# A change to a kernel

A Trainium2 kernel in raw Bass. Each change is traced through the code before it is run; then its result is given, and at the end why.

## The inputs

From the reference program:

~~~python
D_MODEL = 1024
BATCH = 1
SEQ = 512
DEPTH = 4
N_MIXERS = 3
EXPAND = 2
D_INNER = EXPAND * D_MODEL
POOL_WINDOWS = (2, 4, 8, 16)
N_POOL_GROUPS = len(POOL_WINDOWS)
POOL_GROUP = D_INNER // N_POOL_GROUPS
CONV_WIDTH = 3
N_HEADS = 16
QK_NOPE_DIM = 128
QK_ROPE_DIM = 64
V_HEAD_DIM = D_INNER // N_HEADS
Q_LORA_RANK = 384
KV_LORA_RANK = 256
MLA_IN_DIM = Q_LORA_RANK + KV_LORA_RANK + QK_ROPE_DIM + D_INNER
ATTN_SCALE = (QK_NOPE_DIM + QK_ROPE_DIM) ** -0.5
ROPE_BASE = 10000.0
Q_BLOCK = 128
NORM_EPS = 1e-6
MAX_POS_OFFSET = 1024
N_POOL = (DEPTH + 2) // 3
N_CONV = (DEPTH + 1) // 3
N_MLA = DEPTH // 3
DEPTH_2 = 1
HEAD_DIM = 64
SWA_HEADS = 4
SWA_KV_HEADS = 2
SWA_WINDOW = 128
SWA_BLOCK = 128
MOBA_HEADS = 4
MOBA_BLOCK = 256
MOBA_TOPK = 3
MOBA_QCHUNK = 64
DN_HEADS = 4
DN_HEAD_DIM = 128
DN_CONV = 4
DN_CHUNK = 64
D_FF = 2816
FFN_CONV = 3
NEG_INF = -1e30
SWA_Q = SWA_HEADS * HEAD_DIM
SWA_KV = SWA_KV_HEADS * HEAD_DIM
MOBA_W = MOBA_HEADS * HEAD_DIM
def setup_inputs(seed=0):
    out = dict(first_inputs(seed))
    for name, value in second_inputs(seed + 1).items():
        if name != "x":
            out[name + "_2"] = value
    return out
def setup_inputs(seed=0):
    import zlib
    import numpy as np
    out = dict(_drawn_inputs(seed))
    spreads = {}
    factors = {'mla_norm': 8.0,
     'mla_q_norm': 8.0,
     'mla_kv_norm': 8.0,
     'swa_sinks_2': 64.0,
     'ffn_conv_b_2': 3.436}
    for name, (base, spread) in spreads.items():
        noise = np.random.default_rng([zlib.crc32(name.encode()), seed]).standard_normal(out[name].shape)
        drawn = base * np.exp(spread * noise) if base else spread * noise
        out[name] = __import__('jax').numpy.asarray(drawn.astype(out[name].dtype))
    for name, factor in factors.items():
        out[name] = (out[name] * factor).astype(out[name].dtype)
    return out
~~~

## The kernel

This version passes the check below. Parts that the changes do not touch are left out, as marked.

~~~python
import concourse.bass as bass
import concourse.mybir as mybir
from contextlib import ExitStack
F32 = mybir.dt.float32
F32R = mybir.dt.float32r
I32 = mybir.dt.int32
ALU = mybir.AluOpType
ACT = mybir.ActivationFunctionType
AX = mybir.AxisListType
P = 128
S = 512
D = 1024
DI = 2048
DT = D // P
IT = DI // P
# ... lines 16 to 33 left out
RING = 4
BANKS = 4
PHASES = ("pool0", "conv", "mla", "pool1", "mixer", "ffn")
PARAMS = {}
# ... lines 38 to 46 left out
CONSTS = {}
_at = 0
for _name, _n in (("ident", P), ("swap", P), ("causal", P), ("poolfix", 4 * PAD), ("freq", 2), ("phase", 2),
                  ("eps", 1), ("eps2", 1)):
    CONSTS[_name] = _at
    _at += _n
NCONSTS = _at
# ... lines 54 to 93 left out
        self.made = 0
# ... lines 95 to 101 left out
OUT_ORDER = (0, 1, 2, 4, 5, 6, 7, 3)
BIASES = 8
HEADS = range(4)
CHUNKS = S // CHUNK
PAIRS = 2 * CHUNKS
EARLY_OUT = 3
SPARE_BANK = 0
LN2 = 0.6931471805599453
FIRST_Z = "z1"
LAST_Z = "z3"
RESIDUAL_ON_PE = (0, 1, 3, 5, 6)
LOG_AND_EXP = "natural_log_exp_and_others"
def mixer_steps():
    def each(*names):
# ... lines 116 to 125 stand in the diff
        dve += (each(f"e{l + 1}") if l < LEVELS - 1 else []) + each(f"xt{l}")
        act += each(f"yc{l}") + ([("fill", 2 * l - 2), ("fill", 2 * l - 1)] if l <= BIASES // 2 else [])
    pe += [("s", 0)] + each("wh") + each("wt") + each("u") + [("s", 1), ("av", 0), ("av", 1), ("o", 0), ("su", 0), ("av", 2), ("av", 3)]
    act += each("nw") + [("avc", 0), ("avc", 1), ("ex", 0), ("oc", 0), ("avc", 2), ("avc", 3), ("ex", 1)]
    dve += [("mx", 0)] + each("uc") + [("mx", 1), ("st", 0), ("rs", 0)]
    def turned(k):
        pe.append(("t", k))
        act.append(("pc", k))
    def valued(k):
        if k >= 0:
            pe.append(("pv", k))
            act.append(("mc", k))
    for c in range(1, CHUNKS):
        a, b = 2 * c, 2 * c + 1
# ... lines 140 to 162 left out
    dve += [("rs", PAIRS - 1), "scaled"] + each("on")
# ... lines 164 to 184 left out
def program(nc, x_in, stream, params_in, consts_in, consts2_in, pos_in, out, phases):
    ctx = ExitStack()
    with ctx:
        def sb(name, shape, dt=F32, on=ctx):
            return on.enter_context(nc.sbuf_tensor(name, shape, dt))
# ... lines 190 to 192 left out
        consts = sb("consts_sb", [P, NCONSTS])
        ones = sb("ones", [P, P])
        small = sb("small", [P, 16])
        gain_both = sb("gain_both", [P, DT])
        warm = sb("warm", [P, 1])
        x = sb("x_res", [P, DT, S])
        late = ExitStack()
        x_mat = sb("x_mat", [P, 4, 4, CHUNK], F32, late)
        y_mat = sb("y_mat", [P, 4, 4, CHUNK], F32, late)
        e_mat = sb("e_mat", [P, 4, 4, CHUNK], F32, late)
        eg = sb("eg", [P, 4, 4, P], F32, late)
        sb("behind_eg", [P, 4, 4, CHUNK], F32, late)
        v_tok = sb("v_tok", [P, 4, 3, P], F32, late)
        late.close()
        late = ExitStack()
# ... lines 208 to 213 stand in the diff
        pr = sb("pr", [P, 2, 2, S], F32, late)
        pt = sb("pt", [P, 2, 2, S], F32, late)
        late.close()
        xh = sb("xh", [P, DT, S], F32R)
        xl = sb("xl", [P, DT, S], F32R)
        w_stage = sb("w_stage", [P, RING, S])
        w_hi = sb("w_hi", [P, RING, S], F32R)
        w_lo = sb("w_lo", [P, RING, S], F32R)
        stat_over = ExitStack()
        bias_b = sb("bias_b", [P, 4, S], F32, stat_over)
        stat_over.close()
        stat_over = ExitStack()
        q_rope = sb("q_rope", [P, 2, S], F32R, stat_over)
        k_rope_h = sb("k_rope_h", [P, S], F32R, stat_over)
        k_rope_l = sb("k_rope_l", [P, S], F32R, stat_over)
        stat_over.close()
        rstd = sb("rstd", [P, S])
        std = sb("std", [P, S])
        sq = sb("sq", [P, 2, S])
# ... lines 233 to 237 left out
        spare = ExitStack()
        act_l = sb("act_l", [P, FT, S], F32R, spare)
        act_h = sb("act_h", [P, FT, S], F32R, spare)
        zone = ExitStack()
# ... lines 242 to 244 left out
        zone.close()
        zone = ExitStack()
# ... lines 247 to 251 left out
        zone.close()
        zone = ExitStack()
# ... lines 254 to 256 left out
        zone.close()
        spare.close()
        over = ExitStack()
# ... lines 260 to 271 left out
        zs = sb("zs", [P, IT, S], F32, over)
        lat_l = sb("lat_l", [P, 5, S], F32R, over)
        q_sin = sb("q_sin", [P, S], F32, over)
        qn = sb("qn", [P, 2, 2, S], F32, over)
        kn = sb("kn", [P, 2, 2, S], F32, over)
        qr = sb("qr", [P, 2, S], F32, over)
        sn = sb("sn", [P, S], F32, over)
        og = sb("og", [P, 2, S], F32, over)
        over.close()
        over = ExitStack()
        mixed = sb("mixed", [P, DT, S], F32, over)
        kb, decay = mixed[:, 0:4, :], mixed[:, 4:8, :]
        zc = sb("zc", [P, 4, S], F32, over)
        qf = sb("qf", [P, 4, S], F32, over)
        a_q = sb("a_q", [P, 2, S], F32, over)
        raw = sb("raw", [P, S], F32, over)
        rows = sb("rows", [P, S], F32, over)
        a_kv = sb("a_kv", [P, 2, S], F32, over)
        b_v = sb("b_v", [P, 2, S], F32, over)
        reset = sb("reset", [P, S], F32, over)
        cy = sb("cy", [P, 2, S], F32, over)
        kf = sb("kf", [P, 4, S], F32, over)
        vf = sb("vf", [P, 4, S], F32, over)
        b_q = sb("b_q", [P, 2, S], F32, over)
        b_k = sb("b_k", [P, 2, S], F32, over)
        xt = sb("xt", [P, 4, 4, CHUNK], F32, over)
        sb("behind_xt", [P, 4, 4, CHUNK], F32, over)
        squares_over = ExitStack()
        squares8 = sb("squares8", [P, 8, S], F32, squares_over)
        squares_over.close()
        vbeta = sb("vbeta", [P, 4, 4, P], F32, over)
        kdec = sb("kdec", [P, 4, 4, P], F32, over)
        state = sb("state", [P, 4, P], F32, over)
        vnew = sb("vnew", [P, S], F32, over)
        consts2 = sb("consts2_sb", [P, NCONSTS2], F32, over)
        cpad = sb("cpad", [P, 4 + S], F32, over)
        cols = sb("cols", [P, 4, 68], F32, over)
        ceg = sb("ceg", [P, 4, 4], F32, over)
        cbe = sb("cbe", [P, 4, 4], F32, over)
        ckd = sb("ckd", [P, 4, 4], F32, over)
        absy = std
        bias_a = cy.rearrange("p a (h k) -> p (a h) k", k=2 * P)
        egl = sb("egl", [P, 4, 8], F32, over)
        soft = sb("soft", [P, 2, 3, 2], F32, over)
        nega = sb("nega", [P, 1], F32, over)
        less_sinks = sb("less_sinks", [P, 4], F32, over)
        over.close()
        proj = ctx.enter_context(nc.psum_tensor("proj", [P, BANKS, S], F32))
# ... lines 320 to 378 left out
        mix_pe, mix_dve, mix_act = sem("mix_pe"), sem("mix_dve"), sem("mix_act")
        PE_STEP, DVE_STEP, ACT_STEP = (Steps(names) for names in mixer_steps())
# ... lines 381 to 384 left out
        def level(l):
            return consts2[:, l * CHUNK:l * CHUNK + CHUNK].unsqueeze(1).broadcast_to([P, 4, CHUNK])
        def head_bank(h, i):
            return (aux if i == 0 else proj)[:, h, :]
# ... lines 389 to 392 left out
        def lower_of(h):
            return compact(kb[:, h, :])
        def within_of(h):
            return compact(kf[:, h, :])
# ... lines 397 to 418 left out
        def par(name, f):
            at = f + PARAMS[name]
            return params[:, bass.ds(at, 1)]
        def con(name, n=1, at=0):
            return consts[:, CONSTS[name] + at:CONSTS[name] + at + n]
# ... lines 424 to 445 left out
        def stat(kind, qb):
            at = 4 * kind + 2 * (qb % 2)
            return small[:, at:at + 2]
# ... lines 449 to 481 left out
        def _(pool):
            pool.memset(ones[:, :], 1.0).then_inc(stage_free, RING)
            def lo(i, s, first):
                pool.wait_ge(hi_done, i * RING + (first + s + 1))
                at = (first + s) % RING
                pool.tensor_tensor(w_lo[:, at, :], w_stage[:, at, :], w_hi[:, at, :].bitcast(F32),
                                   ALU.subtract).then_inc(stage_free, 1)
# ... lines 489 to 516 left out
            for k in range(PAIRS - 1):
                w = pair_of(k)[3]
                pool.wait_ge(mix_dve, DVE_STEP["rs", k])
# ... lines 520 to 523 left out
                if k % 4 == 3 or k == PAIRS - 2:
                    blk = min(k // 4, 3)
                    pool.wait_ge(mix_act, ACT_STEP["osq", blk])
# ... lines 527 to 530 left out
        def _(pe):
# ... lines 532 to 534 left out
            def products(bank, blocks, rhs, first_wait=None, hold=False):
# ... lines 536 to 540 left out
                for b in range(blocks):
# ... lines 542 to 546 left out
                    cols = slice(b % 4 * P, b % 4 * P + P)
                    hi, lo = rhs(b)
                    pe.matmul(o, w_hi[:, slot, cols], hi, start=(b == 0), stop=False)
                    pe.matmul(o, w_hi[:, slot, cols], lo, start=False, stop=False)
                    mm = pe.matmul(o, w_lo[:, slot, cols], hi, start=False, stop=(b == blocks - 1))
# ... lines 552 to 586 left out
            def stats_with_last_square():
# ... lines 588 to 591 left out
                pe.matmul(aux[:, 0, :], ones[:, :], sq[:, (squares.n - 1) % 2, :], start=False, stop=True).then_inc(stat_done, 1)
            def residual_sums():
                def residual(j):
                    if j >= 3:
                        pe.wait_ge(residual_copied, j - 2)
                    pe.matmul(aux[:, 1 + j % 3, :], con("ident", P), x[:, RESIDUAL_ON_PE[j], :], start=True, stop=False)
                for j in range(3):
                    residual(j)
                for j, f in enumerate(RESIDUAL_ON_PE):
# ... lines 601 to 603 left out
                    pe.matmul(aux[:, 1 + j % 3, :], con("ident", P), y[:, f, :], start=False, stop=True).then_inc(residual_made, 1)
# ... lines 605 to 611 left out
            def latent_attention():
# ... lines 613 to 629 left out
                def up(stationary_blocks, latent, at=0):
# ... lines 631 to 637 left out
                    for b in range(stationary_blocks):
                        cols, k = slice((at + b) * P, (at + b + 1) * P), latent + b
                        pe.matmul(o, w_hi[:, slot, cols], lat_h[:, k, :], start=(b == 0), stop=False)
                        pe.matmul(o, w_hi[:, slot, cols], lat_l[:, k, :], start=False, stop=False)
                        mm = pe.matmul(o, w_lo[:, slot, cols], lat_h[:, k, :], start=False, stop=(b == stationary_blocks - 1))
# ... lines 643 to 685 left out
                def turn(p, qb):
                    for h in (1, 0):
                        pe.wait_ge(probs2_done if h else probs_done, 4 * p + qb + 1)
                        for kb in range(qb + 1):
                            keys = slice(kb * P, kb * P + P)
                            mm = pe.transpose(score_banks(qb, S)[:, h, keys], pr[:, qb % 2, h, keys], con("ident", P))
                    mm.then_inc(turned, 1)
                def values(p, qb):
# ... lines 694 to 700 left out
                    for h in range(2):
                        of_head = slice((2 * (p % 2) + h) * P, (2 * (p % 2) + h) * P + P)
                        for kb in range(qb + 1):
                            mm = pe.matmul(proj[:, h, qb * P:qb * P + P], v_heads[:, p // 2 % 2, kb, of_head],
                                           pt[:, qb % 2, h, kb * P:kb * P + P], start=(kb == 0), stop=(kb == qb))
                    mm.then_inc(pv_done, 1)
                def out_blocks(first, n):
                    o, slot = proj[:, tile.n % BANKS, :], unit.n % RING
                    for b in range(first, first + n):
# ... lines 710 to 713 left out
                        cols = slice(b % 4 * P, b % 4 * P + P)
                        pe.matmul(o, w_hi[:, slot, cols], act_h[:, b, :], start=(b == 0), stop=False)
                        pe.matmul(o, w_hi[:, slot, cols], act_l[:, b, :], start=False, stop=False)
                        mm = pe.matmul(o, w_lo[:, slot, cols], act_h[:, b, :], start=False, stop=(b == IT - 1))
# ... lines 718 to 763 left out
                out_blocks(4, 4)
                scores(p, 3)
                values(p, 1)
                turn(p, 2)
                out_blocks(8, 4)
                values(p, 2)
                turn(p, 3)
                out_blocks(12, 2)
                values(p, 3)
                out_blocks(14, 2)
                tile.up()
                for t in range(DT - 1):
                    products(tile.n % BANKS, IT, of_act)
            def made(ins, name):
# ... lines 778 to 785 stand in the diff
                    if turn:
                        mm = pe.transpose(o, moving(blk), con("ident", P))
                    else:
                        mm = pe.matmul(o, stationary(blk), moving(blk), start=True, stop=True)
                return mm
            def per_chunk(h, b, stationary, moving):
                for blk in range(4):
                    for r in (0, CHUNK):
                        mm = pe.matmul(compact(head_bank(h, b))[r:r + CHUNK, blk, :], stationary(blk, r), moving(blk, r),
                                       start=True, stop=True)
                return mm
            def ident_of(blk, r):
                at = CONSTS["ident"] + r
                return consts[r:r + CHUNK, at:at + CHUNK]
# ... lines 800 to 806 left out
            def delta_products():
                for h in HEADS:
                    pe.wait_ge(heads_in, 4 + 2 * (h + 1))
                    made(pe.matmul(head_bank(h, 0), ones[:, :], squares8[:, h, :], start=True, stop=True), ("ssk", h))
                tiles(5)
                for h in HEADS:
                    pe.wait_ge(heads_in, 12 + 2 * (h + 1))
                    pe.wait_ge(mix_act, ACT_STEP["sk", h])
                    made(pe.matmul(head_bank(h, 0), ones[:, :], squares8[:, 4 + h, :], start=True, stop=True), ("ssq", h))
                tiles(1)
                pe.wait_ge(mix_dve, DVE_STEP["g"])
                pe.wait_ge(mix_act, ACT_STEP["sq", 3])
                for blk in range(4):
                    mm = pe.transpose(head_bank(0, 0)[:, blk * 68:blk * 68 + 68], rows[0:68, blk * P:blk * P + P],
                                      consts[0:68, CONSTS["ident"]:CONSTS["ident"] + 68])
                made(mm, "rowt")
# ... lines 823 to 829 stand in the diff
                    pe.wait_ge(mix_dve, DVE_STEP["kb", h])
                    for r in (0, CHUNK):
                        at = CONSTS["ident"] + 32 + h
                        mm = pe.matmul(compact(head_bank(h, 0))[r:r + CHUNK, :, :],
                                       consts[0:64, at:at + 1].broadcast_to([64, CHUNK]),
                                       rows[0:64, :].rearrange("p (b r k) -> p b r k", r=2, k=CHUNK)[:, :, r // CHUNK, :],
                                       start=True, stop=True)
                    made(mm, ("bg", h))
                tiles(1)
                for h in HEADS:
                    pe.wait_ge(mix_act, ACT_STEP["edt", h])
                    made(per_block(h, 0, None, lambda blk: vf[:, h, blk * P:blk * P + P], turn=True), ("vt", h))
                tiles(1)
                for h in HEADS:
                    pe.wait_ge(mix_act, ACT_STEP["vb", h])
                    made(per_block(h, 0, None, lambda blk: kf[:, h, blk * P:blk * P + P], turn=True), ("kt", h))
                tiles(1)
                for h in HEADS:
                    pe.wait_ge(mix_act, ACT_STEP["kd", h])
                    made(per_chunk(h, 0, tokens_of(kf, h), tokens_of(kb, h)), ("g1", h))
                tiles(1)
                for h in HEADS:
                    pe.wait_ge(mix_dve, DVE_STEP["lt", h])
                    made(per_chunk(h, 0, tokens_of(kf, h), tokens_of(qf, h)), ("g2", h))
                tiles(1)
            def inverse():
                for h in HEADS:
                    pe.wait_ge(mix_dve, DVE_STEP["at", h])
# ... lines 858 to 861 left out
                for l in range(1, LEVELS):
                    for h in HEADS:
                        if l == 1:
                            pe.wait_ge(mix_act, ACT_STEP["xc", h])
                            pe.wait_ge(mix_dve, DVE_STEP["qd", h])
                        else:
                            pe.wait_ge(mix_dve, DVE_STEP[f"xt{l - 1}", h])
                        made(per_chunk(h, 1, chunk_of(e_mat, h), chunk_of(x_mat, h)), (f"y{l}", h))
                    for h in HEADS:
                        pe.wait_ge(mix_act, ACT_STEP[f"yc{l}", h])
# ... lines 872 to 876 left out
                for half in range(2):
                    for first in (0, 2):
                        pair = ((first, CHUNK * half), (first + 1, CHUNK - CHUNK * half))
                        for h, r in pair:
                            if half:
                                pe.wait_ge(mix_pe, PE_STEP["wh", first + 1])
                            else:
                                pe.wait_ge(mix_dve, DVE_STEP[f"xt{LEVELS - 1}", h])
                        for blk in range(4):
                            for h, r in pair:
                                mm = pe.matmul(head_bank(h, 0)[:, blk * P + r:blk * P + r + CHUNK],
# ... lines 888 to 891 left out
                for h in HEADS:
                    if h >= 2:
                        pe.wait_ge(mix_act, ACT_STEP["nw", h - 2])
# ... lines 895 to 899 left out
            def attend(k):
                _, qb, first, w = pair_of(k)
                tl = k // 4
                if k == 1:
                    pe.wait_ge(mix_dve, DVE_STEP["uc", 1])
                if k >= 2:
                    pe.wait_ge(mix_act, ACT_STEP["ex", k - 2])
                if k % 2 == 0 and k >= 6:
                    pe.wait_ge(mix_act, ACT_STEP["mc", k - 5])
# ... lines 909 to 914 left out
            def new_values(c):
                r = CHUNK * (c % 2)
                toks = slice(c * CHUNK, c * CHUNK + CHUNK)
                pe.wait_ge(mix_dve, DVE_STEP["st", c - 1])
# ... lines 919 to 922 left out
            def output_and_update(c, last_value):
                blk, r = c // 2, CHUNK * (c % 2)
                toks = slice(c * CHUNK, c * CHUNK + CHUNK)
                if c:
                    pe.wait_ge(mix_act, ACT_STEP["oc", c - 1] if last_value < 0 else
                               max(ACT_STEP["oc", c - 1], ACT_STEP["mc", last_value]))
# ... lines 929 to 931 left out
                    pe.wait_ge(mix_dve, DVE_STEP["vn", c])
                else:
                    pe.wait_ge(mix_dve, DVE_STEP["uc", 3])
# ... lines 935 to 945 left out
            def turn_values_in(blk):
                if blk < 2:
                    pe.wait_ge(mix_act, ACT_STEP["nw", 2 + blk])
                else:
                    pe.wait_ge(mix_act, ACT_STEP["avc", blk - 2])
                for i, v in enumerate((a_kv[:, 1, :], b_v[:, 0, :], b_v[:, 1, :])):
                    mm = pe.transpose(aux[:, 2 + blk % 2, i * P:i * P + P], v[:, blk * P:blk * P + P], con("ident", P))
                made(mm, ("av", blk))
            def turn(k):
                w = pair_of(k)[3]
                pe.wait_ge(mix_act, ACT_STEP["pc", k - 1] if k else ACT_STEP["avc", 3])
                if k < PAIRS - 1:
                    pe.wait_ge(pair_scaled, k + 1)
                else:
                    pe.wait_ge(mix_dve, DVE_STEP["scaled"])
                for t in range(2):
                    for kb_ in range(w // P):
                        mm = pe.transpose(aux[:, 2 + t, kb_ * P:kb_ * P + P],
                                          probs[:, k % 3, t, kb_ * P:kb_ * P + P], con("ident", P))
                made(mm, ("t", k))
            def values(k, outputs_read):
# ... lines 967 to 969 left out
                if among_scores(k):
                    pe.wait_ge(mix_act, max(ACT_STEP["pc", k], ACT_STEP["ex", k + 3]))
                else:
                    pe.wait_ge(mix_act, max(ACT_STEP["pc", k], ACT_STEP["oc", outputs_read]))
                    if k:
                        pe.wait_ge(mix_act, ACT_STEP["mc", k - 2 if among_scores(k - 1) else k - 1])
                for kb_ in range(w // P):
                    for t, head in enumerate(pair_heads(tl)):
                        at = 64 * t if tl < 2 else P + 64 * head
                        mm = pe.matmul(values_bank(k)[64 * t:64 * t + 64, :],
                                       v_tok[:, first // P + kb_, at // P, at % P:at % P + 64],
# ... lines 981 to 983 left out
            def output_sums(blk):
                pe.wait_ge(mix_act, ACT_STEP["osq", blk] if blk < 2 else max(ACT_STEP["osq", blk], ACT_STEP["nl", blk - 2]))
                made(pe.matmul(norm_bank(blk), ones[:, :], squares_of(blk), start=True, stop=True), ("ns", blk))
            def hybrid_mixer():
# ... lines 988 to 1006 left out
                pe.wait_ge(mix_act, max(ACT_STEP["ex", PAIRS - 2], ACT_STEP["mc", PAIRS - 5]))
                pe.wait_ge(mix_dve, DVE_STEP["vn", CHUNKS - 1])
                output_sums(0)
                output_sums(1)
                pe.wait_ge(mix_act, ACT_STEP["ex", PAIRS - 1])
# ... lines 1012 to 1026 left out
                pe.wait_ge(mix_act, ACT_STEP["nl", 2])
# ... lines 1028 to 1030 left out
            def out_products(k):
                pe.wait_ge(al_done, al.n + k + 1)
                hi, lo = of_mixed(k)
                for t in range(TOGETHER):
# ... lines 1035 to 1037 left out
                    o, slot, cols = proj[:, (tile.n + t) % BANKS, :], unit.n % RING, slice(b % 4 * P, b % 4 * P + P)
                    pe.matmul(o, w_hi[:, slot, cols], hi, start=(k == 0), stop=False)
                    pe.matmul(o, w_hi[:, slot, cols], lo, start=False, stop=False)
                    mm = pe.matmul(o, w_lo[:, slot, cols], hi, start=False, stop=(k == DT - 1))
# ... lines 1042 to 1044 left out
            def together(tiles_of, first_wait, ks):
                pe.wait_ge(taken, tile.now(TOGETHER))
                for k in range(ks):
                    first_wait(k)
                    hi, lo = tiles_of(k)
                    for t in range(TOGETHER):
# ... lines 1051 to 1053 left out
                        o, slot, cols = proj[:, (tile.n + t) % BANKS, :], unit.n % RING, slice(b % 4 * P, b % 4 * P + P)
                        pe.matmul(o, w_hi[:, slot, cols], hi, start=(k == 0), stop=False)
                        pe.matmul(o, w_hi[:, slot, cols], lo, start=False, stop=False)
                        mm = pe.matmul(o, w_lo[:, slot, cols], hi, start=False, stop=(k == ks - 1))
# ... lines 1058 to 1097 left out
        def _(act):
# ... lines 1099 to 1101 left out
            def his(n):
                for _ in range(n):
# ... lines 1104 to 1110 left out
                    act.activation(w_hi[:, u % RING, :], w_stage[:, u % RING, :], ACT.Copy).then_inc(hi_done, 1)
                    unit.up()
            def square(of, gain=1.0):
                if sqs.n > 1:
                    act.wait_ge(ssum_done, sqs.now() - 1)
                act.activation(sq[:, sqs.n % 2, :], of, ACT.Square, scale=gain).then_inc(sq_done, 1)
# ... lines 1117 to 1183 left out
            def operand(slot, wait, value):
                act.wait_ge(wait, value)
                act.activation(act_h[:, slot, :], prod[:, :], ACT.Copy).then_inc(ah_done, 1)
            def latent_attention():
# ... lines 1188 to 1206 left out
                for t in range(IT):
# ... lines 1208 to 1210 left out
                    act.activation(zs[:, t, :], zs[:, t, :], ACT.Silu).then_inc(silu_done, 1)
# ... lines 1212 to 1216 left out
                    if t == 14:
                        act.wait_ge(k_rot_done, 1)
                        act.activation(k_rope_h[:, :], k_rot[:, :], ACT.Copy).then_inc(k_rope_hi, 1)
                assert unit.n == attention_unit + 4
                v_tiles = iter([j for j, (kind, _, _) in enumerate(UP_TILES) if kind == "v"])
                def take_v(quad, blk):
                    j = next(v_tiles)
                    up_ready(act, j, attention_unit)
                    act.activation(v_heads[:, quad % 2, blk, :], up_bank(j), ACT.Copy).then_inc(v_taken, 1)
# ... lines 1226 to 1234 left out
                def copy_turned(p, qb):
# ... lines 1236 to 1239 left out
                    act.activation(pt[:, qb % 2, :, 0:w], score_banks(qb, w), ACT.Copy).then_inc(pt_done, 1)
                def rope_hi(p):
                    act.wait_ge(up_taken, 6 * p + 5)
                    for h in range(2):
                        half = slice(64 * h, 64 * h + 64)
                        act.activation(q_rope[half, h, :], qr[half, p % 2, :], ACT.Copy).then_inc(q_rope_hi, 1)
                def heads_hi(p):
                    for h in range(2):
                        act.wait_ge(og_done, 2 * p + h + 1)
                        act.activation(act_h[:, 2 * p + h, :], og[:, h, :], ACT.Copy).then_inc(ah_done, 1)
# ... lines 1250 to 1283 left out
            def hybrid_mixer():
                act.dma_start(consts2[:, :], consts2_in).then_inc(consts2_loaded, 16)
                ins, convs = Count(), Count()
                def made(i, name):
                    i.then_inc(mix_act, 1)
                    act.wait_ge(mix_act, ACT_STEP.next(name))
                made(act.activation(nega[32:36, :], params[32:36, PARAMS["a_log"]:PARAMS["a_log"] + 1], ACT.Exp), "nega")
                made(act.activation(nega[32:36, :], nega[32:36, :], ACT.Copy, scale=-1.0), "minus")
# ... lines 1292 to 1299 left out
                def front_tile(i):
                    kind, h = FRONT[i][0], int(FRONT[i][1]) if FRONT[i] != "ba" else 0
                    if kind == "z":
                        act.wait_ge(taken, tile.now() - 1 + BANKS)
                        made(act.activation(zc[:, h, :], zc[:, h, :], ACT.Silu), ("zs", h))
                    elif kind == "v":
                        conv_tile(vf[:, h, :])
                    elif kind == "k":
                        conv_tile(kf[:, h, :], squares8[:, h, :])
                    elif kind == "q":
                        conv_tile(qf[:, h, :], squares8[:, 4 + h, :])
                for i in range(len(FRONT)):
                    his(FIRST_HIS[i] if i < len(FIRST_HIS) else 2)
                    tile.up()
                    if i:
                        front_tile(i - 1)
                tile.up()
                front_tile(len(FRONT) - 1)
                tile.n -= 1
                def his_of(tiles):
                    his(2 * tiles)
                    tile.up(tiles)
                act.wait_ge(mix_dve, DVE_STEP["ydt"])
                made(act.activation(raw[0:4, :], raw[0:4, :], ACT.Tanh, scale=0.5), "tanh")
                made(act.activation(absy[32:36, :], absy[32:36, :], ACT.Tanh, scale=0.5), "e1")
# ... lines 1325 to 1330 stand in the diff
                his_of(1)
# ... lines 1332 to 1337 stand in the diff
                act.wait_ge(mix_dve, DVE_STEP["cols"])
                made(act.activation(ceg[:, :, :], cols[:, :, 32:36], ACT.Exp), "cexp")
                for h in HEADS:
                    made(act.activation(squares8[:, 4 + h, :], squares8[:, 4 + h, :], ACT.Exp, scale=-0.5), ("rq", h))
                his_of(1)
                act.wait_ge(mix_dve, DVE_STEP["cd"])
                made(act.activation(ckd[:, :, :], ckd[:, :, :], ACT.Exp), "ckd")
                his_of(1)
                for h in HEADS:
                    act.wait_ge(mix_dve, DVE_STEP["dt", h])
                    made(act.activation(decay_of(h), decay_of(h), ACT.Exp), ("edt", h))
                his_of(1)
                for h in HEADS:
                    act.wait_ge(mix_pe, PE_STEP["vt", h])
                    for blk in range(4):
                        ins = act.activation(vbeta[:, h, blk, :], head_bank(h, 0)[:, blk * P:blk * P + P], ACT.Copy,
                                             scale=cols[:, blk, h:h + 1])
                    made(ins, ("vb", h))
                his_of(1)
                for h in HEADS:
                    act.wait_ge(mix_dve, DVE_STEP["kbe", h])
                    for blk in range(4):
                        ins = act.activation(kdec[:, h, blk, :], head_bank(h, 0)[:, blk * P:blk * P + P], ACT.Copy,
                                             scale=ckd[:, blk, h:h + 1])
                    made(ins, ("kd", h))
                his_of(3)
                for h in HEADS:
                    act.wait_ge(mix_pe, PE_STEP["x1", h])
                    made(act.activation(x_mat[:, h, :, :], compact(head_bank(h, 0)), ACT.Copy), ("xc", h))
                for h in HEADS:
                    act.wait_ge(mix_pe, PE_STEP["bg2", h])
                    made(act.activation(egl[:, h, :], head_bank(h, 1)[:, CHUNK - 1::CHUNK], ACT.Exp), ("egl", h))
                    made(act.activation(eg[:, h, :, :], blocks_of(head_bank(h, 1)), ACT.Exp), ("eg", h))
                for l in range(1, LEVELS):
                    for h in HEADS:
                        act.wait_ge(mix_pe, PE_STEP[f"y{l}", h])
                        made(act.activation(y_mat[:, h, :, :], compact(head_bank(h, 1)), ACT.Copy), (f"yc{l}", h))
                    if l == 1:
                        act.wait_ge(consts2_loaded, 16)
                        act.wait_ge(mix_dve, DVE_STEP["e1", 3])
                    for i in range(2 * l - 2, 2 * l) if l <= BIASES // 2 else ():
# ... lines 1379 to 1382 left out
                        made(act.activation(to, dist, ACT.Copy, scale=-slope), ("fill", i))
                for h in HEADS:
                    act.wait_ge(mix_pe, PE_STEP["wt", h])
                    made(act.activation(vf[:, h, :], head_bank(h, 0), ACT.Copy, scale=-1.0), ("nw", h))
                def values_in(blk):
                    act.wait_ge(mix_pe, PE_STEP["av", blk])
                    made(act.activation(v_tok[:, blk, :, :], blocks_of(aux[:, 2 + blk % 2, 0:3 * P]), ACT.Copy), ("avc", blk))
                def exponentials(k):
                    tl, w = k // 4, pair_of(k)[3]
                    act.wait_ge(mix_dve, DVE_STEP["mx", k])
# ... lines 1393 to 1403 left out
                def turned(k):
                    w = pair_of(k)[3]
                    act.wait_ge(mix_pe, PE_STEP["t", k])
                    made(act.activation(probs_t[:, k % 2, :, 0:w], aux[:, 2:4, 0:w], ACT.Copy), ("pc", k))
                def outputs_in(c):
                    act.wait_ge(mix_pe, PE_STEP["o", c])
                    made(act.activation(mixed[:, 4:8, c * CHUNK:c * CHUNK + CHUNK],
                                        aux[:, 1, 0:4 * CHUNK].rearrange("p (h k) -> p h k", k=CHUNK), ACT.Copy), ("oc", c))
                def valued(k):
# ... lines 1413 to 1416 left out
                    made(act.activation(mixed[:, tl, qb * P:qb * P + P], values_bank(k), ACT.Copy), ("mc", k))
                    if qb == 3 and tl < 3:
                        hi_of_mixed(tl)
                def hi_of_mixed(k):
                    act.activation(act_h[:, k, :], mixed[:, k, :], ACT.Copy).then_inc(ah_done, 1)
# ... lines 1422 to 1457 left out
                act.wait_ge(mix_dve, DVE_STEP["on", 3])
# ... lines 1459 to 1469 left out
            for f in range(DT):
# ... lines 1471 to 1474 left out
                if f == 4:
                    act.dma_start(params[:, DT:], params_in[:, DT:]).then_inc(consts_loaded, 16)
                    act.dma_start(consts[:, :], consts_in).then_inc(consts_loaded, 16)
# ... lines 1478 to 1483 left out
            for n, ph in enumerate(phases):
# ... lines 1485 to 1525 left out
                if ph == "ffn":
                    def gated(f, ahead_of_gate=2, ahead_of_product=2):
                        his(ahead_of_gate)
                        for t, at in enumerate((f, f + FT)):
                            act.wait_ge(taken, tile.up() + BANKS)
                            act.activation(yg[:, t, :], gpad[:, t, 0:S], ACT.Identity, bias=par("ffn_conv_b", at),
                                           scale=par("ffn_conv_w", at)).then_inc(tap_done, 1)
# ... lines 1533 to 1545 left out
                    for j, f in enumerate(RESIDUAL_ON_PE):
                        act.wait_ge(residual_made, j + 1)
                        act.activation(x[:, f, :], aux[:, 1 + j % 3, :], ACT.Copy).then_inc(residual_copied, 1)
        @block.vector
        def _(dve):
# ... lines 1551 to 1562 left out
            def add_square(total=ssum):
                dve.wait_ge(sq_done, sqs.up())
                dve.tensor_tensor(total[:, :], total[:, :], sq[:, (sqs.n - 1) % 2, :], ALU.add).then_inc(ssum_done, 1)
# ... lines 1566 to 1572 left out
            def operand_lo(f, gain, twice=False):
                dve.wait_ge(xh_done, hs.up())
                dve.scalar_tensor_tensor(xl[:, f, :], x[:, f, :], gain_both[:, bass.ds(f, 1)] if twice else par(gain, f),
                                         xh[:, f, :].bitcast(F32), ALU.mult, ALU.subtract).then_inc(xl_done, 1)
# ... lines 1577 to 1646 left out
            def rest(slot):
                als.up()
                dve.wait_ge(ah_done, als.now())
                dve.tensor_tensor(act_l[:, slot, :], prod[:, :], act_h[:, slot, :].bitcast(F32),
                                  ALU.subtract).then_inc(al_done, 1)
# ... lines 1652 to 1665 left out
            def latent_attention():
                for t in range(5):
# ... lines 1668 to 1670 left out
                    if t == 3:
                        dve.tensor_copy(total[:, :], sq[:, (sqs.n - 1) % 2, :]).then_inc(ssum_done, 1)
                    else:
                        dve.tensor_tensor(total[:, :], total[:, :], sq[:, (sqs.n - 1) % 2, :], ALU.add).then_inc(ssum_done, 1)
# ... lines 1675 to 1687 left out
                for f in range(5):
                    gain_f = par("q_norm", f) if f < 3 else par("kv_norm", f - 3)
                    dve.wait_ge(lath_done, f + 1)
                    dve.scalar_tensor_tensor(lat_l[:, f, :], lat[:, f, :], gain_f, lat_h[:, f, :].bitcast(F32),
                                             ALU.mult, ALU.subtract).then_inc(lat_done, 1)
                for t in range(IT):
                    take(dve.tensor_tensor(zs[:, t, :], bank(2), rstd[:, :], ALU.mult))
# ... lines 1695 to 1705 left out
                    if t == 15:
                        dve.wait_ge(k_rope_hi, 1)
                        dve.tensor_tensor(k_rope_l[:, :], k_rot[:, :], k_rope_h[:, :].bitcast(F32),
                                          ALU.subtract).then_inc(k_rope_lo, 1)
# ... lines 1710 to 1726 left out
                def rope_lo(p):
                    dve.wait_ge(q_rope_hi, 2 * p + 2)
                    for h in range(2):
                        mine, other = slice(64 * h, 64 * h + 64), slice(64 - 64 * h, 128 - 64 * h)
                        dve.tensor_tensor(q_rope[other, h, :], qr[mine, p % 2, :], q_rope[mine, h, :].bitcast(F32),
                                          ALU.subtract).then_inc(q_rope_lo, 1)
                def take_k(p, h):
                    took(dve.tensor_copy(kn[:, p % 2, h, :], next_up()))
                def row_max(p, qb):
# ... lines 1736 to 1738 left out
                    link(dve.tensor_tensor(diagonal, diagonal, con("causal", P).unsqueeze(1).broadcast_to([P, 2, P]), ALU.add))
# ... lines 1740 to 1750 left out
                def gated_heads(p):
                    dve.wait_ge(pv_done, 4 * p + 4)
                    for h in range(2):
                        dve.tensor_tensor(og[:, h, :], proj[:, h, :], zs[:, 2 * p + h, :], ALU.mult).then_inc(og_done, 1)
                    dve.wait_ge(og_done, 2 * p + 2)
                def heads_lo(p):
                    for h in range(2):
                        als.up()
                        dve.wait_ge(ah_done, als.now())
                        dve.tensor_tensor(act_l[:, 2 * p + h, :], og[:, h, :], act_h[:, 2 * p + h, :].bitcast(F32),
                                          ALU.subtract).then_inc(al_done, 1)
# ... lines 1762 to 1800 left out
            def hybrid_mixer():
# ... lines 1802 to 1817 left out
                def made(ins, name):
                    ins.then_inc(mix_dve, 1)
                    dve.wait_ge(mix_dve, DVE_STEP.next(name))
# ... lines 1821 to 1823 left out
                for name in FRONT:
                    if name == "ba":
# ... lines 1826 to 1828 left out
                        made(dve.scalar_tensor_tensor(absy[32:36, :], raw[32:36, :], -1.0, raw[32:36, :], ALU.mult, ALU.max), "ydt")
                        link(dve.tensor_scalar(less_sinks[:, :], params[:, PARAMS["sinks"]:PARAMS["sinks"] + 4], -1.0, None,
                                               ALU.mult))
                    elif name[0] == "z":
# ... lines 1833 to 1837 left out
                        if name == FIRST_Z:
                            link(dve.memset(rows[:, :], 0.0))
# ... lines 1840 to 1848 left out
                def normed(to, h, lengths, name, step):
                    dve.wait_ge(mix_act, ACT_STEP[step, h])
# ... lines 1851 to 1853 left out
                        made(dve.tensor_tensor(to[:, h, :], to[:, h, :], lengths, ALU.mult), (name, h))
                def norm_key(h):
                    normed(kf, h, squares8[:, h, :], "kf", "rk")
                def norm_query(h):
                    normed(qf, h, squares8[:, 4 + h, :], "qf", "rq")
                take_tile()
                dve.wait_ge(mix_act, ACT_STEP["tanh"])
                made(dve.tensor_scalar(rows[0:4, :], raw[0:4, :], 0.5, 0.5, ALU.mult, ALU.add), "beta")
                for f in range(4, DT):
                    scaled_x(f)
                dve.wait_ge(mix_act, ACT_STEP["ln"])
                link(dve.scalar_tensor_tensor(raw[32:36, :], raw[32:36, :], 0.0, absy[32:36, :], ALU.max, ALU.subtract))
                link(dve.tensor_scalar(raw[32:36, :], raw[32:36, :], LN2, nega[32:36, :], ALU.add, ALU.mult))
                link(dve.tensor_tensor_scan(rows[32:36, :], reset[32:36, :], raw[32:36, :], 0.0, ALU.mult, ALU.add))
# ... lines 1868 to 1873 stand in the diff
                norm_key(0)
                norm_key(1)
                take_tile()
                norm_key(2)
                norm_key(3)
                dve.wait_ge(mix_act, ACT_STEP["cexp"])
                link(dve.tensor_tensor(cbe[:, :, :], cols[:, :, 0:4], ceg[:, :, :], ALU.mult))
                made(dve.tensor_tensor(ckd[:, :, :], cols[:, :, 64:68], cols[:, :, 32:36], ALU.subtract), "cd")
                for h in HEADS:
                    dve.wait_ge(mix_pe, PE_STEP["bb", h])
                    made(dve.tensor_tensor(kb[:, h, :], kf[:, h, :], head_bank(h, 0), ALU.mult), ("kb", h))
                take_tile()
                norm_query(0)
                norm_query(1)
                dve.wait_ge(consts2_loaded, 16)
                mask_t = consts2[:, CONSTS2["mask_t"]:CONSTS2["mask_t"] + CHUNK].unsqueeze(1).broadcast_to([P, 4, CHUNK])
                ident_c = consts2[:, CONSTS2["ident_c"]:CONSTS2["ident_c"] + CHUNK].unsqueeze(1).broadcast_to([P, 4, CHUNK])
                for h in HEADS:
                    dve.wait_ge(mix_pe, PE_STEP["bg", h])
                    link(dve.tensor_tensor(decay_of(h), compact(head_bank(h, 0)),
                                           cols[:, :, 32 + h:33 + h].broadcast_to([P, 4, CHUNK]), ALU.subtract))
# ... lines 1895 to 1899 left out
                for h in HEADS:
                    dve.wait_ge(mix_pe, PE_STEP["kt", h])
                    for blk in range(4):
                        ins = dve.tensor_scalar(vf[:, h, blk * P:blk * P + P], head_bank(h, 0)[:, blk * P:blk * P + P],
# ... lines 1904 to 1906 left out
                for h in HEADS:
                    dve.wait_ge(mix_pe, PE_STEP["g1", h])
                    made(dve.tensor_tensor(lower_of(h), compact(head_bank(h, 0)), decay_of(h), ALU.mult), ("lt", h))
# ... lines 1910 to 1912 left out
                for h in HEADS:
                    dve.wait_ge(mix_pe, PE_STEP["g2", h])
                    made(dve.tensor_tensor(within_of(h), compact(head_bank(h, 0)), decay_of(h), ALU.mult), ("at", h))
                take_tile()
                for h in HEADS:
                    made(dve.tensor_tensor(e_mat[:, h, :, :], lower_of(h), level(1), ALU.mult), ("e1", h))
                for h in HEADS:
                    dve.wait_ge(mix_act, ACT_STEP["eg", h])
                    made(dve.tensor_tensor(blocks_of(qf[:, h, :]), blocks_of(qf[:, h, :]), eg[:, h, :, :], ALU.mult), ("qd", h))
                for l in range(1, LEVELS):
# ... lines 1923 to 1926 left out
                    for h in HEADS:
                        dve.wait_ge(mix_pe, PE_STEP[f"p{l}", h])
                        if l < LEVELS - 1:
                            link(dve.tensor_tensor(x_mat[:, h, :, :], x_mat[:, h, :, :], compact(head_bank(h, 1)),
                                                   ALU.subtract))
                        made(dve.tensor_tensor(xt[:, h, :, :], xt[:, h, :, :], compact(head_bank(h, 0)),
                                               ALU.subtract), (f"xt{l}", h))
                dve.wait_ge(std_done, stds.n)
                def scale_of(k):
                    sums = soft[:, k % 2, 1, :]
                    dve.wait_ge(mix_act, ACT_STEP["ex", k])
# ... lines 1938 to 1949 left out
                def lo_of_mixed(k):
                    als.up()
                    dve.wait_ge(ah_done, als.now())
                    dve.tensor_tensor(act_l[:, k, :], mixed[:, k, :], act_h[:, k, :].bitcast(F32),
                                      ALU.subtract).then_inc(al_done, 1)
                dve.wait_ge(mix_act, ACT_STEP["fill", BIASES - 1])
# ... lines 1956 to 1991 left out
                for blk in range(4):
                    toks = slice(blk * P, blk * P + P)
                    dve.wait_ge(mix_act, ACT_STEP["nr", blk])
# ... lines 1995 to 2011 left out
            for n, ph in enumerate(phases):
# ... lines 2013 to 2016 left out
                if ph.startswith("pool"):
                    link(dve.memset(upad[:, :, 0:PAD], 0.0))
                    for g, w in enumerate(WINDOWS):
                        for t in range(4):
                            u = upad[:, t % 2, :]
                            take(dve.tensor_tensor(u[:, PAD:PAD + S], bank(2), rstd[:, :], ALU.mult))
                            link(dve.tensor_tensor_scan(wsum[:, :], u[:, PAD:PAD + S], u[:, PAD - w:PAD - w + S],
                                                        0.0, ALU.add, ALU.subtract))
                            link(dve.tensor_tensor(wsum[:, 0:PAD], wsum[:, 0:PAD], con("poolfix", PAD, PAD * g),
                                                   ALU.mult))
                            dve.scalar_tensor_tensor(prod[:, :], wsum[:, :], 1.0 / w, u[:, PAD:PAD + S],
                                                     ALU.mult, ALU.subtract).then_inc(prod_done, 1)
# ... lines 2029 to 2096 left out
def weight_blocks(a, phase):
    import numpy as np
    out = []
    def tile(w, cols, pad=None):
        ks = w.shape[0] // P
        for k in range(ks):
            out.append(w[k * P:(k + 1) * P, cols:cols + P])
# ... lines 2104 to 2187 left out
def pack(a, phases):
# ... lines 2189 to 2194 left out
    def put(name, v, at=0):
        v = np.asarray(v).reshape(-1, P).T
        params[:, PARAMS[name] + at:PARAMS[name] + at + v.shape[1]] = v
# ... lines 2198 to 2208 left out
    consts = np.zeros((P, NCONSTS), np.float32)
    p, c = np.arange(P)[:, None], np.arange(P)[None, :]
    consts[:, CONSTS["ident"]:CONSTS["ident"] + P] = p == c
    consts[:, CONSTS["swap"]:CONSTS["swap"] + P] = (p // 64 == c // 64) & (p % 64 == (c + 32) % 64)
    consts[:, CONSTS["causal"]:CONSTS["causal"] + P] = np.where(c <= p, 0.0, -1e30)
    for g, w in enumerate(WINDOWS):
        t = np.arange(PAD)
        consts[:, CONSTS["poolfix"] + g * PAD:CONSTS["poolfix"] + (g + 1) * PAD] = w / np.minimum(t + 1, w)
# ... lines 2217 to 2219 left out
    consts[:, CONSTS["freq"]], consts[:, CONSTS["phase"]] = inv, np.float32(np.pi / 2)
    consts[:, CONSTS["freq"] + 1] = np.where(i % 64 < 32, inv, -inv)
    consts[:, CONSTS["eps"]] = EPS
    consts[:, CONSTS["eps2"]] = EPS * EPS
# ... lines 2224 to 2234 left out
    return {
        "consts2": c2,
        "x": np.ascontiguousarray(a["x"].reshape(S, DT, P).transpose(2, 1, 0)),
        "stream": stream, "params": params, "consts": consts,
        "pos": np.ascontiguousarray(np.broadcast_to(a["positions"].reshape(1, S), (P, S))),
    }
def kernel(**inputs):
# ... lines 2242 to 2250 left out
    program(nc, aps["x"], aps["stream"], aps["params"], aps["consts"], aps["consts2"], aps["pos"], out, PHASES)
    r = run_bass_kernel_spmd(nc, [arrays], core_ids=[0])
    return np.ascontiguousarray(r.results[0]["out"].transpose(2, 1, 0)).reshape(1, S, D)
~~~

## The check

Each version is built for the chip and then run in the instruction-level simulator with its race detector on. The run must end, and the outputs must be finite and agree with the reference within bounds. A version can fail by a data race, a semaphore race, a deadlock, NaN or inf, wrong values, a read of memory that it has not written, or a refusal by the build. The simulator fills memory that was never written with NaN and refuses most reads of bytes that still belong to an earlier tile.

## Change 1, to the kernel above

~~~diff
--- before.py
+++ after.py
@@ -116,10 +116,10 @@
         return [(n, h) for h in HEADS for n in names]
     pe = each("ssk") + each("ssq") + ["rowt"] + each("bb") + each("bg") + each("vt") + each("kt") + each("g1") + each("g2")
     pe += each("x1") + each("bg2")
-    dve = ["ydt", "beta", "g", "cols"] + each("kf") + ["cd"] + each("kb")
+    dve = ["ydt", "beta", "g", "rl", "cols"] + each("kf") + ["cd"] + each("kb")
     dve += [("qf", 0), ("qf", 1)] + each("dt") + [("qf", 2), ("qf", 3)] + each("kbe") + each("lt", "xt0") + each("at")
     dve += each("e1") + each("qd")
-    act = ["nega", "minus"] + each("zs") + ["tanh", "e1", "ln"] + each("sk") + each("sq") + each("rk") + ["cexp"] + each("rq") + ["ckd"]
+    act = ["nega", "minus"] + each("zs") + ["tanh", "e1", "ln"] + [("hot", 0), ("hot", 1)] + each("sk") + each("sq") + ["rh"] + each("rk") + ["cexp"] + each("rq") + ["ckd"]
     act += each("edt") + each("vb") + each("kd") + each("xc") + each("egl", "eg")
     for l in range(1, LEVELS):
         pe += each(f"y{l}") + each(f"p{l}")
@@ -208,6 +208,12 @@
         probs = sb("probs", [P, 3, 2, S], F32, late)
         osq = sb("osq", [P, 2, 4, P], F32, late)
         probs_t = sb("probs_t", [P, 2, 2, S], F32, late)
+        late.close()
+        late = ExitStack()
+        sb("ahead_of_rows", [P, 2, S], F32, late)
+        rows_h = sb("rows_h", [P, S], F32R, late)
+        rows_l = sb("rows_l", [P, S], F32R, late)
+        hot = sb("hot", [P, 2, 4, P], F32R, late)
         late.close()
         late = ExitStack()
         v_heads = sb("v_heads", [P, 2, 4, S], F32, late)
@@ -778,8 +784,9 @@
                 ins.then_inc(mix_pe, 1)
                 PE_STEP.next(name)
             def spread_row(h, b, row):
-                return pe.matmul(head_bank(h, b), consts[0:64, CONSTS["ident"] + row:CONSTS["ident"] + row + 1]
-                                 .broadcast_to([64, P]), rows[0:64, :], start=True, stop=True)
+                one = hot[0:64, row // 32, row % 32, :]
+                pe.matmul(head_bank(h, b), one, rows_h[0:64, :], start=True, stop=False)
+                return pe.matmul(head_bank(h, b), one, rows_l[0:64, :], start=False, stop=True)
             def per_block(h, b, stationary, moving, turn=False):
                 for blk in range(4):
                     o = blocks_of(head_bank(h, b))[:, blk, :]
@@ -823,7 +830,8 @@
                 tiles(1)
                 for h in HEADS:
                     if h == 0:
-                        pe.wait_ge(mix_dve, DVE_STEP["cols"])
+                        pe.wait_ge(mix_act, ACT_STEP["hot", 1])
+                        pe.wait_ge(mix_dve, max(DVE_STEP["rl"], DVE_STEP["cols"]))
                     made(spread_row(h, 0, h), ("bb", h))
                 tiles(1)
                 for h in HEADS:
@@ -1325,6 +1333,10 @@
                 his_of(1)
                 act.preload_act_table_set(LOG_AND_EXP)
                 made(act.activation(absy[32:36, :], absy[32:36, :], ACT.Ln, bias=ones[32:36, 0:1]), "ln")
+                for i in range(2):
+                    at = CONSTS["ident"] + 32 * i
+                    made(act.activation(hot[0:64, i, :, :], consts[0:64, at:at + 4].unsqueeze(2).broadcast_to([64, 4, P]), ACT.Copy),
+                         ("hot", i))
                 for h in HEADS:
                     act.wait_ge(mix_pe, PE_STEP["ssk", h])
                     made(act.activation(squares8[:, h, :], head_bank(h, 0), ACT.Ln, bias=con("eps")), ("sk", h))
@@ -1332,6 +1344,8 @@
                 for h in HEADS:
                     act.wait_ge(mix_pe, PE_STEP["ssq", h])
                     made(act.activation(squares8[:, 4 + h, :], head_bank(h, 0), ACT.Ln, bias=con("eps")), ("sq", h))
+                act.wait_ge(mix_dve, DVE_STEP["g"])
+                made(act.activation(rows_h[0:64, :], rows[0:64, :], ACT.Copy), "rh")
                 for h in HEADS:
                     made(act.activation(squares8[:, h, :], squares8[:, h, :], ACT.Exp, scale=-0.5), ("rk", h))
                 his_of(1)
@@ -1868,6 +1882,8 @@
                 made(dve.tensor_copy(rows[64:68, :].rearrange("p (c k) -> p c k", k=CHUNK),
                                      rows[32:36, CHUNK - 1::CHUNK].unsqueeze(2).broadcast_to([4, CHUNKS, CHUNK])), "g")
                 take_tile()
+                dve.wait_ge(mix_act, ACT_STEP["rh"])
+                made(dve.tensor_tensor(rows_l[0:64, :], rows[0:64, :], rows_h[0:64, :].bitcast(F32), ALU.subtract), "rl")
                 take_tile()
                 dve.wait_ge(mix_pe, PE_STEP["rowt"])
                 made(dve.tensor_copy(cols[:, :, :], head_bank(0, 0)[:, 0:4 * 68].rearrange("p (b k) -> p b k", k=68)), "cols")
~~~

### Trace

1. Hunks in order.
 - Step lists: DVE gains "rl" between "g" and "cols". ACT gains ("hot",0), ("hot",1) after "ln", and "rh" between "sq" and "rk".
 - Buffers: a new `late` overlay holds a 4 KiB pad, `rows_h`, `rows_l` and `hot`, all three in F32R.
 - `spread_row`: one fp32 matmul becomes two F32R matmuls over `hot` and `rows_h`/`rows_l`.
 - PE before "bb": waits on ("hot",1) and on max of "rl" and "cols".
 - ACT: two copies fill `hot`; one copy after a wait on "g" fills `rows_h`.
 - DVE: a wait on "rh", then a subtract into `rows_l`.

2. Do the step names match issue order? ACT issues "ln", `("hot", i)` for i = 0 and 1, "sk" 0..3, "sq" 0..3, "rh", "rk", exactly as listed. DVE issues "g", a take, "rl", a take, "cols", also as listed. Both `made` helpers increment and then wait for the value of `next(name)`, so the counters remain consistent and each engine waits for its own previous step.

3. Can the new waits form a cycle? "rh" waits for DVE "g". DVE reaches "g" after ACT's "ln", which precedes "rh". ACT also needs PE "ssq" for "sq". PE's "ssq" needs `heads_in` and ACT's "sk", both earlier. DVE then makes one `take_tile()` before waiting for "rh". Counting PE tiles back from the end of `delta_products`, that take is the last of `tiles(5)` and the next is the tile behind "ssq". The `his_of(1)` behind "sk" stands before "rh", so the first take does not need anything behind "rh"; the second take comes after "rl". PE "rowt" waits on "g" and ("sq",3), neither of which needs "rl". No cycle appears in these lines.

4. Operands. ACT copies `consts[0:64, at:at + 4]`, broadcast to [64,4,128], into F32R; the values are 0 and 1. `hot[0:64, row // 32, row % 32, :]` for row = h gives [0,h], whose columns are all identity column h; for row = 32+h it gives [1,h]. Stationary [64,128] and moving [64,512] are both F32R, and the output is one 2 KiB bank. The group opens with `start=True` and ends with `stop=True`, and no other group is open in that bank between the two. By the PSUM rules of the Trainium skill the second matmul adds where the first set the bits. Legal and numerically sound.

5. Are all bytes of `rows[0:64]` written before "rh"? `link(dve.memset(rows[:, :], 0.0))` clears it at FIRST_Z, "beta" writes 0:4, the scan writes 32:36, and "g" follows both on DVE. ACT waits on "g". `rows_h` partitions 0 to 63 are then full, "rl" waits on "rh", and PE waits on "rl". Reads before writing are excluded for "bb"; ("hot",1) covers both halves of `hot`.

6. Overlay offsets, per partition, with CHUNK = 64 from the 64-row halves of a 128-token block. All `late` stacks start at the same base.
 - First stack: `x_mat` 0–4 KiB, `y_mat` 4–8, `e_mat` 8–12, `eg` 12–20, pad 20–24, `v_tok` 24–30.
 - New stack: pad 2·512·4 = 4 KiB at 0–4, `rows_h` 4–6, `rows_l` 6–8, `hot` 2·4·128·4 = 4 KiB at 8–12.
 So `rows_h` and `rows_l` lie over `y_mat`, and `hot` over `e_mat`. The footprint ends at 12 KiB, below the other stacks, so no space is added.

7. Who reads the new buffers last? The step list has "bg2" after "x1" on PE. ACT takes `head_bank(h, 1)` behind "bg2" for `egl` and `eg`: the decay row spread over all partitions. The issuing call is in lines 858 to 861, left out. The `b` argument of `spread_row` and the second half of `hot` (rows 32..35) have no printed use other than this one, so "bg2" is taken to be `spread_row(h, 1, 32 + h)`. It reads `hot[0:64, 1, h, :]` at 10 KiB + 512·h bytes, and `rows_h`, `rows_l` at 4–8 KiB.

8. Does a `y_mat` write overrun `rows_h`? "yc1" waits for `PE_STEP["y1", h]`, and "y1" is issued on PE after every "bg2". The Trainium skill says matmuls start and complete in program order, so all "bg2" reads are finished. Closed by `act.wait_ge(mix_pe, PE_STEP[f"y{l}", h])`. The `x_mat` write "xc" can run beside "bg2", but 0–4 KiB is the pad.

9. Does an `e_mat` write overrun `hot`? DVE code behind "at":
 `take_tile()`
 `made(dve.tensor_tensor(e_mat[:, h, :, :], lower_of(h), level(1), ALU.mult), ("e1", h))`
 No wait on `mix_pe` stands between ("at",3) and these four. The last PE wait is ("g2",3). The take matches the `tiles(1)` that PE issues behind "g2", before `inverse()` begins. So DVE knows PE progress only up to that tile, before "x1" and "bg2".

10. Bytes by trip. "e1" 0 writes 8–9 KiB and "e1" 1 writes 9–10, the half used by "bb"; those reads are complete, since DVE waited on ("bb",h). "e1" 2 writes 10–11 KiB, the columns `hot[:,1,0]` and `hot[:,1,1]`. "e1" 3 writes 11–12 KiB, `hot[:,1,2]` and `hot[:,1,3]`. The writes cover all 128 partitions; "bg2" reads partitions 0 to 63 of the same bytes.

11. Could PE nevertheless be forced ahead? "x1" for h = 3 waits on `DVE_STEP["at", 3]`, so "bg2" 0, behind it, starts only after "at" 3. That same step releases DVE towards "e1". Both sides leave from one point: PE has the small "x1" matmuls of head 3 and then eight 512-column F32R matmuls, while DVE has the `take_tile()` and four 256-element multiplies. The first later link from "bg2" to DVE is ("eg",h), waited for at "qd", after all "e1". Before the change "bg2" read `consts` and `rows`, which "e1" does not touch, so no wait was needed there.

12. Remaining places: `mixed`, `squares8` and the banks of "bb" are unchanged. The old tenants of 4–12 KiB, `v_heads` among them, belong to the `mla` phase, two phases earlier. `probs` comes after the inverse.

13. Weighing: step order, operands, initialisation and `y_mat` close. The open pair is DVE "e1" 2 and 3 writing over `hot[:, 1, :]` while PE "bg2" may still read it. It is unordered on every schedule, so the race detector is expected to report it before any wrong values reach an output. The only reserve is the left-out "bg2" call.

Verdict before the run: it fails with a data race (chance of passing: 7 in 100).

### Result

The version failed with a data race.

~~~text
RaceCondition: Single-core race (core 0)
WRITE(hot) without proper synchronization with prior op READ(xh) which is PE instruction #6908, but this WRITE is only synchronized with PE instructions through #6893.
Prior Instruction I-5049 :  PE Matmult out=[dt.float32@proj_set:[[2048, 128], [1, 512]]] in=[dt.float32r@xh_set+2048:[[4096, 128], [1, 512]], dt.float32r@w_lo_set+1536:[[2048, 128], [1, 128]]] start_tensor_calc=False stop_tensor_calc=False tile_size=(128, 128) tile_position=(0, 0) 
Current Instruction I-9676 : ACT Activation wait:S[mix_act]>=9 out=[dt.float32r@hot_set:[[1024, 64], [1, 512]]] in=[dt.float32@consts_sb_set:[[454, 64], [1, 4], [0, 128]], 0, 1, 0] func=ActivationFunctionType.Copy  update:S[mix_act]++1
~~~

## Trying a fix

ACT's first `hot` copy (`mix_act` at 9, so behind "ln") is ordered only through PE #6893; PE #6908, a projection matmul, still reads `xh`. Each `late` stack is closed before `xh` is allocated, so `xh` starts at their base: element 2048 is 8 KiB, where the change puts `hot`. `rows_h` and `rows_l` at 4-8 KiB overwrite `xh` blocks 2 and 3, likely needed by every projection up to the tile behind "g2". A wait cannot help: "bb" falls between those tiles. The new buffers need bytes dead from "ln" to "bg2": the unnamed 4 KiB `behind_xt` for `hot`, and `sq`, under `bias_b`, for the row pair. That also removes step 9's overlap with `e_mat`.

~~~diff
--- before.py
+++ after.py
@@ -211,10 +211,4 @@
         late.close()
         late = ExitStack()
-        sb("ahead_of_rows", [P, 2, S], F32, late)
-        rows_h = sb("rows_h", [P, S], F32R, late)
-        rows_l = sb("rows_l", [P, S], F32R, late)
-        hot = sb("hot", [P, 2, 4, P], F32R, late)
-        late.close()
-        late = ExitStack()
         v_heads = sb("v_heads", [P, 2, 4, S], F32, late)
         pr = sb("pr", [P, 2, 2, S], F32, late)
@@ -228,4 +222,9 @@
         stat_over = ExitStack()
         bias_b = sb("bias_b", [P, 4, S], F32, stat_over)
+        stat_over.close()
+        stat_over = ExitStack()
+        sb("ahead_of_rows", [P, 2, S], F32, stat_over)
+        rows_h = sb("rows_h", [P, S], F32R, stat_over)
+        rows_l = sb("rows_l", [P, S], F32R, stat_over)
         stat_over.close()
         stat_over = ExitStack()
@@ -302,5 +301,5 @@
         b_k = sb("b_k", [P, 2, S], F32, over)
         xt = sb("xt", [P, 4, 4, CHUNK], F32, over)
-        sb("behind_xt", [P, 4, 4, CHUNK], F32, over)
+        hot = sb("hot", [P, 2, 4, P], F32R, over)
         squares_over = ExitStack()
         squares8 = sb("squares8", [P, 8, S], F32, squares_over)
~~~

No space is added: `hot` fills the 4 KiB pad, and the row pair lies behind `rstd` and `std`, exactly on `sq`. "rh" follows "g", so earlier DVE uses of `sq` are over; the `bias_b` fills follow "y1", hence "bg2" on PE. The risk is a left-out use of `sq` or of the pad's bytes during the mixer, or a wait cycle around "rh" that the race hid. These look unlikely. Chance of passing: 82 in 100.

The patched version passed the check.

The run confirms that the new places pass together; neither was tested alone, and the patched version was not run on a chip. The patch cures the fault, adds no wait and keeps the whole change; only the spare pad is given up. "dead from "ln" to "bg2"" is too strict for the row pair: its first write is "rh". That `sq` and the pad are idle was a guess at left-out lines.

## Why change 1 failed

An overlay's bytes belong also to whatever is allocated later over them from the same base, a permanent buffer included: allocation order decides. The earlier mixer tenants were protected: "e1" follows the DVE take behind "g2", and "xc" waits for "x1", behind the last tile.

A chip would likely be harmed too: PE's "ssq" waits for "sk", behind "hot", so the eight `tiles(1)` after it would likely take overwritten `xh` slots. Not run.

The trace in hindsight. The forecast was right, but by a wrong cause: steps 9–11 and 13 decided for `e_mat` over `hot`. Step 12 is false: "The old tenants of 4–12 KiB, `v_heads` among them, belong to the `mla` phase"; `xh` is a tenant too, and PE still reads it as ACT writes `hot`. Step 13's "The open pair" is false as the sole one, and its "The only reserve is the left-out "bg2" call" for the same reason. Step 6 missed `xh` too. Step 7 rests on the left-out "bg2" call; the `e_mat` race was not reached by the run and stays unsettled. The patched version does not have it, since `hot` no longer shares bytes with `e_mat`.

To carry over. When a buffer is added to an overlay that is closed before other buffers are allocated, lay its byte range over every later buffer that it reaches, as well as over the sibling overlays. Check that nobody still reads what those bytes held at the new buffer's first write, and that nobody else writes them until its last read is done.
